# A change to a kernel

A Trainium2 kernel in raw Bass. Each change is traced through the code before it is run; then its result is given, and at the end why.

## The inputs

From the reference program:

~~~python
D_MODEL = 2048
BATCH = 1
SEQ = 512
DEPTH = 2
GRID_W = 64
CTX_LEN = 256
HEAD_DIM = 128
N_Q_HEADS = 12
N_KV_HEADS = 4
GQA_GROUP = N_Q_HEADS // N_KV_HEADS
WINDOW = 128
BLOCK = WINDOW
ATTN_WIDTH = N_Q_HEADS * HEAD_DIM
KV_WIDTH = N_KV_HEADS * HEAD_DIM
FOURIER_WIDTH = D_MODEL - ATTN_WIDTH
FOURIER_GROUPS = 4
FOURIER_GROUP_DIM = FOURIER_WIDTH // FOURIER_GROUPS
MIX0_WIDTH = ATTN_WIDTH + FOURIER_WIDTH
SPLIT0 = (ATTN_WIDTH, ATTN_WIDTH + KV_WIDTH, ATTN_WIDTH + 2 * KV_WIDTH,
          ATTN_WIDTH + 2 * KV_WIDTH + FOURIER_WIDTH)
IN0_WIDTH = ATTN_WIDTH + 2 * KV_WIDTH + FOURIER_WIDTH + MIX0_WIDTH
POOL_WINDOWS = (2, 4, 8, 16)
POOL_GROUPS = len(POOL_WINDOWS)
POOL_WIDTH = D_MODEL
POOL_GROUP_DIM = POOL_WIDTH // POOL_GROUPS
IN1_WIDTH = 2 * POOL_WIDTH
ROPE_BASE = 10000.0
ROPE_PAIRS_PER_AXIS = HEAD_DIM // 4
RMS_EPS = 1e-6
kernel_name = "hybrid_swa_fourier_pool_prefix_dit"
_drawn_inputs = setup_inputs
def setup_inputs(seed: int = 0) -> dict:
    key = jax.random.key(seed)
    ks = jax.random.split(key, 20)
    D = D_MODEL
    nrm = jax.random.normal
    f32 = jnp.float32
    return {
        "x": nrm(ks[0], (BATCH, SEQ, D), f32),
        "c": nrm(ks[1], (BATCH, D), f32),
        "ctx": nrm(ks[2], (BATCH, CTX_LEN, D), f32),
        "c_ctx": nrm(ks[3], (D,), f32),
        "l0_norm": 1.0 + 0.1 * nrm(ks[4], (D,), f32),
        "l0_w_mod": nrm(ks[5], (D, 3 * D), f32) * (0.5 * D ** -0.5),
        "l0_b_mod": 0.02 * nrm(ks[6], (3 * D,), f32),
        "l0_w_in": nrm(ks[7], (D, IN0_WIDTH), f32) * D ** -0.5,
        "l0_sink": nrm(ks[8], (N_Q_HEADS,), f32),
        "l0_w_f": nrm(ks[9], (FOURIER_GROUPS, FOURIER_GROUP_DIM, FOURIER_GROUP_DIM), f32) * FOURIER_GROUP_DIM ** -0.5,
        "l0_w_out": nrm(ks[10], (MIX0_WIDTH, D), f32) * MIX0_WIDTH ** -0.5,
        "l1_norm": 1.0 + 0.1 * nrm(ks[11], (D,), f32),
        "l1_w_mod": nrm(ks[12], (D, 3 * D), f32) * (0.5 * D ** -0.5),
        "l1_b_mod": 0.02 * nrm(ks[13], (3 * D,), f32),
        "l1_w_in": nrm(ks[14], (D, IN1_WIDTH), f32) * D ** -0.5,
        "l1_w_grp": nrm(ks[15], (POOL_GROUPS, POOL_GROUP_DIM, POOL_GROUP_DIM), f32) * POOL_GROUP_DIM ** -0.5,
        "l1_scale": 1.0 + 0.1 * nrm(ks[16], (POOL_WIDTH,), f32),
        "l1_w_out": nrm(ks[17], (POOL_WIDTH, D), f32) * POOL_WIDTH ** -0.5,
        "final_norm": 1.0 + 0.1 * nrm(ks[18], (D,), f32),
    }
def setup_inputs(seed=0):
    import zlib
    import numpy as np
    out = dict(_drawn_inputs(seed))
    spreads = {}
    factors = {'ctx': 4.68,
     'l0_norm': 4.558,
     'l0_b_mod': 7.149,
     'l0_sink': 8.0,
     'l1_b_mod': 4.23,
     'l1_scale': 15.145,
     'l1_norm': 3.361}
    for name, (base, spread) in spreads.items():
        noise = np.random.default_rng([zlib.crc32(name.encode()), seed]).standard_normal(out[name].shape)
        drawn = base * np.exp(spread * noise) if base else spread * noise
        out[name] = __import__('jax').numpy.asarray(drawn.astype(out[name].dtype))
    for name, factor in factors.items():
        out[name] = (out[name] * factor).astype(out[name].dtype)
    return out
~~~

## The kernel

This version passes the check below. Parts that the changes do not touch are left out, as marked.

~~~python
from contextlib import ExitStack
import numpy as np
import concourse.bass as bass
from concourse import mybir
P = 128
D = 2048
SEQ = 512
CTX = 256
KT = D // P
GROUP = 4
QUADRANT = P // 4
COLS = GROUP * P
# ... lines 13 to 20 left out
PAD = 8
WIDE = SEQ + 2 * PAD
# ... lines 23 to 42 left out
H_X, H_MIX0, H_L1, H_MIX1 = starts(2 * KT, KT, KT)
# ... lines 44 to 48 left out
V_C, V_BM0, V_BMB, V_G0, V_G1, V_GF, V_LS, V_SINK, V_END = starts(
# ... lines 50 to 56 left out
class Chain:
    def __init__(self, eng, sem):
        self.eng, self.sem, self.base, self.n = eng, sem, 0, 0
    def link(self, ins):
        self.n += 1
        ins.then_inc(self.sem, 1)
        self.eng.wait_ge(self.sem, self.base + self.n)
    def loop(self, i, per, first=0):
        self.before, self.per = self.n, per
# ... lines 66 to 102 left out
QUARTER = HALF // 2
COSINE_TILES = 3
FT_COLS = (QUARTER + 1, QUARTER + 1, QUARTER, QUARTER, QUARTER - 1)
FT_TILES = len(FT_COLS)
*FT_FROM, TURN_COLS = starts(*FT_COLS)
_, C_ODD, S_ODD, S_EVEN, _ = starts(QUARTER + 1, QUARTER, QUARTER, QUARTER - 1)
FT_INTO = (0, 0, C_ODD, S_ODD, S_EVEN)
def build(nc, mod0, weights, modb, cond_in, xT, ctxT, vectors, wf, ident_in, masks_in, rope_in, dft_tok_in,
          dft_ch_in, edges_in, outT):
    with ExitStack() as whole:
        def sb(name, shape, dt, scope=whole):
            return scope.enter_context(nc.sbuf_tensor(name, shape, dt))
        def sem(name):
            return whole.enter_context(nc.semaphore(name))
        raw = sb("raw", [P, RAW_SLOTS, 2, COLS], F32)
        w_hi = sb("w_hi", [P, 2, 2, COLS], F32R)
        w_lo = sb("w_lo", [P, 2, 2, COLS], F32R)
        h_hi = sb("h_hi", [P, KT, SEQ], F32R)
        h_lo = sb("h_lo", [P, KT, SEQ], F32R)
        main = sb("main", [P, KT, SEQ], F32)
        tmp = sb("tmp", [P, 2, WIDE], F32)
        scratch = sb("scratch", [P, SEQ], F32)
        vec = sb("vec", [P, V_END], F32)
        ones_r = sb("ones_r", [P, P], F32R)
# ... lines 127 to 137 stand in the diff
        cond_row = sb("cond_row", [P, D], F32)
        rope = sb("rope", [P, 2, SEQ], F32)
        modacc = sb("modacc", [P, 2, GROUP], F32)
        modsum = sb("modsum", [P, GROUP], F32)
        tok_stat = sb("tok_stat", [P, 2, BLOCKS], F32)
        kv_cols = 2 * (SEQ + CTX) * KV_HEADS + 2 * SEQ
        with ExitStack() as s:
            kvmem = sb("kvmem", [P, kv_cols], F32, s)
            with ExitStack() as z:
                hc_hi = sb("hc_hi", [P, KT, CTX], F32R, z)
                hc_lo = sb("hc_lo", [P, KT, CTX], F32R, z)
            with ExitStack() as z:
                dft_tok = sb("dft_tok", [P, TURN_COLS], F32, z)
                folded = sb("folded", [P, FG, 2, HALF + 1], F32, z)
                quarters = sb("quarters", [P, FG, 4, QUARTER], F32, z)
                dft_ch = sb("dft_ch", [P, 2, P], F32, z)
                wf_sb = sb("wf_sb", [P, FG, P], F32, z)
                mixer = sb("mixer", [P, FG, 2 * P], F32, z)
                half_ft = sb("half_ft", [P, 2, FT_TILES, P], F32, z)
            with ExitStack() as z:
                pt_hi = sb("pt_hi", [P, 5, GQA * P], F32R, z)
                pt_lo = sb("pt_lo", [P, 5, GQA * P], F32R, z)
                q_hi = sb("q_hi", [P, 2, GQA, P], F32R, z)
                q_lo = sb("q_lo", [P, 2, GQA, P], F32R, z)
                k_hi = sb("k_hi", [P, SEQ + CTX], F32R, z)
                k_lo = sb("k_lo", [P, SEQ + CTX], F32R, z)
                v_hi = sb("v_hi", [P, BLOCKS + CTX_TILES, P], F32R, z)
                v_lo = sb("v_lo", [P, BLOCKS + CTX_TILES, P], F32R, z)
            with ExitStack() as z:
                pooled = sb("pooled", [P, KT, SEQ], F32, z)
        with ExitStack() as s:
# ... lines 169 to 204 left out
        last_squares = [tmp[:, 0, 0:SEQ], tmp[:, 1, 0:SEQ], scratch[:], ubuf[:, 1, 0:SEQ]]
# ... lines 206 to 217 left out
        ctx_landed, vec_landed, rope_landed = sem("ctx_landed"), sem("vec_landed"), sem("rope_landed")
        fft_landed, attn_landed, stored = sem("fft_landed"), sem("attn_landed"), sem("stored")
# ... lines 220 to 231 left out
        hi_ready, lo_ready, weights_used = sem("hi_ready"), sem("lo_ready"), sem("weights_used")
        tile_ready, split_hi, split_done = sem("tile_ready"), sem("split_hi"), sem("split_done")
# ... lines 234 to 281 left out
                    sp.dma_start(ctx_t.rearrange("p t n -> p (t n)"), ctxT).then_inc(ctx_landed, 16)
                    sp.dma_start(ctx_eye, ident_in).then_inc(ctx_eye_landed, 16)
            for j in range(RAW_SLOTS):
                sp.wait_ge(mod_used, BATCHES - 3 + j // 2)
                load(weights[HALVES + j], j)
            with sp.Fori(1, (G_END - 1) * HALVES // RAW_SLOTS) as q:
                for j in range(RAW_SLOTS):
                    sp.wait_ge(lo_ready, q * RAW_SLOTS + (HALVES + j + 1 - RAW_SLOTS))
                    load(weights[q * RAW_SLOTS + (HALVES + j)], j)
            late = len(LATE_POOL_TILES)
            for h in range(2):
                first = (0, late)[h]
                for t in range(first, KT, 2):
                    sp.wait_ge(out_ready, h * KT + t + 2 - first)
                    sp.dma_start(outT[h, t // 2], finals[:, h, t:t + 2].rearrange("p t n -> p (t n)")).then_inc(stored, 16)
            sp.wait_ge(stored, 16 * (KT - late // 2))
        @block.gpsimd
        def _(pool):
            def load(src, slot):
                pool.dma_start(modchunk[:, slot], src).then_inc(chunk_landed[slot], 16)
            def load_keys(u):
                pool.wait_ge(lo_ready, u)
                pool.dma_start(key_raw.rearrange("p a n -> p (a n)"), weights[u]).then_inc(key_landed, 16)
            pool.wait_ge(mod_used, BY_TILES * GROUP + 1)
# ... lines 306 to 315 stand in the diff
                load(modb[j], j)
            with pool.Fori(1, M_END * HALVES // 2) as q:
                for j in range(2):
                    pool.wait_ge(acc_step, q * 2 + (j - 1))
                    load(modb[q * 2 + j], j)
            pool.wait_ge(root_copied, 1)
            for t in LATE_POOL_TILES:
                nc.gpsimd.tensor_tensor(finals[:, 1, t], main[:, t, halves[1]], rstd[:, halves[1]],
                                        ALU.mult).then_inc(pool_out, 1)
        @block.scalar
        def _(act):
            def hi(n, j, grp=0, free=True):
                if isinstance(n, int) and n == G_K and j < HALVES:
                    landed, first = (first_key_landed, 0) if j < BY_TILES else (key_landed, BY_TILES)
                    act.wait_ge(landed, (j + 1 - first) * 16)
                    src = key_raw
                else:
                    act.wait_ge(raw_landed[j % RAW_SLOTS], (n * 2 + (j // RAW_SLOTS - 1 + RAW_LANDINGS)) * 16)
                    src = raw[:, j % RAW_SLOTS]
                if grp is None:
                    act.wait_ge(p_used, 2 * (j - 2) + 2)
                elif free and j <= HALVES:
                    act.wait_ge(weights_used, (n - grp) * (HALVES - 1) + (j - 1))
                nc.scalar.copy(w_hi[:, j % 2], src).then_inc(hi_ready, 1)
# ... lines 340 to 350 left out
            def root(k, dst):
                act.wait_ge(var_ready, k)
                nc.scalar.activation(dst, dst, ACT.Sqrt).then_inc(rstd_ready, 1)
            def split(index, x, dst, bias=None):
                act.wait_ge(tile_ready, index + 1 - (KT if index >= H_L1 else 0))
                if bias is None:
                    ins = nc.scalar.copy(dst, x)
                else:
                    ins = nc.scalar.activation(dst, x, ACT.Identity, bias=bias)
                ins.then_inc(split_hi, 1)
            def group(n, b, evac=None, ctx_banks=None, side=None, grp=0, begun=False):
                for s in range(HALVES - 1):
                    if s or not begun:
                        hi(n, s + 2, grp=grp)
                    if side:
                        side(s)
                if evac:
                    for m in range(GROUP):
                        act.wait_ge(bank_done, b * GROUP + m + 1)
                        nc.scalar.copy(evac(m), ps[:, BANKS[b][m]]).then_inc(bank_free, 1)
                else:
                    act.wait_ge(bank_done, (b + 1) * GROUP)
                if ctx_banks:
                    act.wait_ge(cbank_done, ctx_banks)
# ... lines 375 to 381 stand in the diff
                    t = 2 * p + r
                    x, dst = ((main[:, t], h_hi[:, t]), (ctx_t[:, t], hc_hi[:, t]))[v]
                    split(H_X + split_at(p, v) + r, x, dst, mod0_v[:, 0, t, v:v + 1])
            for t in range(KT):
                if t % 4 == 0:
                    act.wait_ge(x_landed[t // 4], 16)
                square(t)
            nc.scalar.activation(stat[:, 0, 0:1], vec[:, V_G0:V_G0 + 1], ACT.Sqrt, scale=0.0)
            hi(G_K, 0, free=False)
            root(1, rstd_x)
            split_pair(0, 0)
            for j in range(PAIRS):
                square_context(j)
            act.wait_ge(var_ready, 2)
            nc.scalar.activation(tok_stat[:, 0, 0:CTX_TILES], tok_stat[:, 1, 0:CTX_TILES],
                                 ACT.Sqrt).then_inc(ctx_root_ready, 1)
            split_pair(0, 1)
            nc.scalar.copy(rstd_c, ps[:, 5, 0:CTX]).then_inc(rstd_ready, 1)
            hi(G_K, 1, free=False)
            split_pair(1, 0)
            split_pair(1, 1)
            for p in range(2, PAIRS):
                hi(G_K, p)
                split_pair(p, 0)
                split_pair(p, 1)
            hi(G_K, HALVES)
            for k in range(2):
# ... lines 409 to 413 left out
                nc.scalar.activation(row_tanh, cond_row[:, half], ACT.Tanh, scale=0.5).then_inc(cond_row_tanh, 1)
# ... lines 415 to 436 left out
            def keys_and_first_queries(i):
                piece(k_hi[:, 0:SEQ], keys[:, i])
                piece(k_hi[:, SEQ:], keys_c[:, i])
                piece(q_hi[:, 0], main[:, bass.ds(i * GQA + FG, GQA), 0:P])
# ... lines 441 to 480 left out
            def tanh_bank(b, ready, m):
                act.wait_ge(bank_done, b * GROUP + (m + 1))
                act.wait_ge(tile_ready, ready + (m - 1))
                nc.scalar.activation(tmp[:, m % 2, 0:SEQ], ps[:, m], ACT.Tanh, scale=0.5).then_inc(tanh_done, 1)
# ... lines 485 to 489 left out
            def reload_x(q):
                act.wait_ge(split_done, H_MIX0 + 4 * q + 4)
                act.dma_start(main[:, 4 * q:4 * q + 4].rearrange("p t n -> p (t n)"), xT[q]).then_inc(res_landed, 16)
            def place_sink(i, k):
                width = score_width(k)
                nc.scalar.copy(probs[k % 2][:, width - 1:width],
                               vec[:, bass.ds(i * GQA + (V_SINK + k % GQA), 1)]).then_inc(sink_placed, 1)
# ... lines 497 to 502 left out
            def attention(i, first=False, last=False):
                for k in range(STEPS + 2):
                    if k == 1:
                        piece(v_hi[:, 0:BLOCKS], values[:, :, bass.ds(i * P, P)])
                        piece(v_hi[:, BLOCKS:], values_c[:, :, bass.ds(i * P, P)])
                    if k in QUERY_SLOTS:
# ... lines 509 to 511 left out
                        piece(q_hi[:, n % 2], main[:, bass.ds(i * GQA + FG, GQA), n * P:(n + 1) * P])
# ... lines 513 to 522 left out
                    if first and k == 3 * GROUP - 2:
                        begin_swap(3 * GROUP + (GROUP - 1), 3 * GROUP + (GROUP - 1))
                        swap_rows(main[:, 3 * GROUP + (GROUP - 1)], scratch, range(0, P // 2, 32))
                    elif first and k == 3 * GROUP - 1:
                        swap_rows(main[:, 3 * GROUP + (GROUP - 1)], scratch, range(P // 2, P, 32)).then_inc(swapped, 1)
                    elif first and k % 3 == 1 and k < 3 * GROUP:
                        m = k // 3
                        swap(3 * GROUP + m, main[:, 3 * GROUP + m], scratch, 3 * GROUP + m)
                    if last and k in TILE_SLOTS:
                        for t in (2 * TILE_SLOTS.index(k), 2 * TILE_SLOTS.index(k) + 1):
                            split(H_MIX0 + t, main[:, t], h_hi[:, t])
# ... lines 534 to 555 left out
            for t in range(EARLY, KT):
                split(H_MIX0 + t, main[:, t], h_hi[:, t])
# ... lines 558 to 590 left out
            for g in range(GROUP):
# ... lines 592 to 596 left out
                for m in range(GROUP):
                    t = GROUP * g + m
                    act.wait_ge(p_used, GROUP * (g + 1))
                    nc.scalar.activation(pooled[:, t], ps[:, POOL_BANKS[g][m]], ACT.Identity,
                                         scale=vec[:, V_LS + t:V_LS + t + 1]).then_inc(grp_free, 1)
            def tanh_gate(g, m):
                act.wait_ge(z_ready, g * GROUP + m + 1)
                act.wait_ge(tile_ready, T_MIX1 + g * GROUP + m - 1)
                nc.scalar.activation(tmp[:, m % 2, 0:SEQ], zbuf[m % 2], ACT.Tanh, scale=0.5,
# ... lines 606 to 618 left out
            for i in range(GROUP - 1):
                group(G_O1 + i, B_O1 + i, side=gate_beside(GROUP - 1) if i == 0 else None, grp=1)
                residual_squares(B_O1 + i, SUM_1 + i * GROUP, i * GROUP, range(GROUP if i < GROUP - 2 else 2))
                if i == 0:
                    act.dma_start(eye, ident_in).then_inc(eye_landed, 16)
                    act.wait_ge(squared, SQ_1 + GROUP)
                    for t in LATE_POOL_TILES:
                        nc.scalar.activation(main[:, t], main[:, t], ACT.Identity,
                                             scale=vec[:, V_GF + t:V_GF + t + 1]).then_inc(gained, 1)
# ... lines 628 to 648 left out
                hi(G_END - 1, s + 2, grp=1)
            half_squares(1)
            half_root(1)
            act.wait_ge(root_spread, 3)
            nc.scalar.copy(rstd[:, halves[1]], ps[:, ROOT_BANKS[1], halves[1]]).then_inc(root_copied, 1)
            for k in range(0, len(LATE_POOL_TILES), 2):
                act.wait_ge(pool_out, k + 2)
                act.dma_start(outT[1, k // 2], finals[:, 1, k:k + 2].rearrange("p t n -> p (t n)")).then_inc(pool_stored, 16)
            act.wait_ge(pool_stored, 16 * (len(LATE_POOL_TILES) // 2))
        @block.vector
        def _(dve):
            chain = Chain(dve, own)
            modv_flat = modv[:].rearrange("p a t -> p (a t)")
            def lo(n, j):
                dve.wait_ge(hi_ready, n * HALVES + (j + 1))
                src = key_raw if isinstance(n, int) and n == G_K and j < HALVES else raw[:, j % RAW_SLOTS]
                nc.vector.tensor_tensor(w_lo[:, j % 2], src, w_hi[:, j % 2].bitcast(F32),
                                        ALU.subtract).then_inc(lo_ready, 1)
            def job(cg, j):
                half = j % 2
                dve.wait_ge(chunk_landed[half], (cg * GROUP + (j // 2 + 1)) * 16)
                nc.vector.tensor_tensor_reduce(
                    out=modchunk[:, half], in0=modchunk[:, half], in1=cond_row[:, half * (D // 2):(half + 1) * (D // 2)],
                    scale=0.5, scalar=0.0, op0=ALU.mult, op1=ALU.add,
                    accum_out=modacc[:, half, j // 2:j // 2 + 1]).then_inc(acc_step, 1)
            def reduced(cg):
                dve.wait_ge(acc_step, cg * HALVES + HALVES)
                chain.link(nc.vector.tensor_tensor(modsum[:], modacc[:, 0], modacc[:, 1], ALU.add))
                nc.vector.tensor_tensor(modv_flat[:, bass.ds(cg * GROUP, GROUP)], modsum[:],
                                        vec[:, bass.ds(cg * GROUP + V_BMB, GROUP)], ALU.add).then_inc(modv_ready, 1)
            def set_of_jobs(cg):
                def at(s):
                    job(cg, s)
                    if s == HALVES - 1:
                        reduced(cg)
                return at
            def early_jobs(stage):
                first = sum(sum(counts) for counts in EARLY_JOBS[0:stage])
                def at(s):
                    done = first + sum(EARLY_JOBS[stage][0:s])
                    for f in range(done, done + EARLY_JOBS[stage][s]):
                        cg, j = divmod(f, HALVES)
                        job(cg, j)
                        if j == HALVES - 1:
                            reduced(cg)
                return at
            def group(n, jobs=None, finish=None, side=None, last=False, begun=False):
                for s in range(HALVES - 1 if not last else HALVES - 2):
                    if s or not begun:
                        lo(n, s + 2)
                    if jobs:
                        jobs(s)
                    if side:
                        side(s)
                if jobs:
                    jobs(HALVES - 1)
# ... lines 705 to 708 left out
            def variance(k, sums, dst, n):
# ... lines 710 to 713 left out
                chain.link(nc.vector.tensor_scalar(scratch[:, 0:n], sums, 1.0 / D, EPS, ALU.mult, ALU.add))
                nc.vector.reciprocal(dst, scratch[:, 0:n]).then_inc(var_ready, 1)
# ... lines 716 to 718 left out
            def split(index, x, hi_part, dst, shift=None):
# ... lines 720 to 723 left out
                else:
                    ins = nc.vector.scalar_tensor_tensor(out=dst, in0=x, scalar=shift, in1=h, op0=ALU.add,
                                                         op1=ALU.subtract)
                ins.then_inc(split_done, 1)
            def rotate_part(k, x, t, part):
# ... lines 729 to 731 left out
                elif part == 1:
                    chain.link(nc.vector.tensor_tensor(x, x, rope[:, 0], ALU.mult))
                else:
                    nc.vector.tensor_tensor(x, x, t, ALU.add).then_inc(roped, 1)
# ... lines 736 to 742 left out
            def residual(b, t0, layer_gate):
                for m in range(GROUP):
                    dve.wait_ge(bank_done, b * GROUP + (m + 1))
                    t = t0 + m
                    nc.vector.scalar_tensor_tensor(out=main[:, t], in0=ps[:, BANKS[b][m]],
                                                   scalar=modv[:, layer_gate, t:t + 1], in1=main[:, t], op0=ALU.mult,
                                                   op1=ALU.add).then_inc(bank_free, 1)
            def clear_sum():
                for half in range(2):
                    nc.vector.memset(ssum[:, half * CTX:(half + 1) * CTX], 0.0).then_inc(sq_added, 1)
            def add_squares(index, added, tiles=range(GROUP)):
                for m in tiles:
                    dve.wait_ge(squared, index + (m + 1))
                    dve.wait_ge(sq_added, added + (m + 2))
                    nc.vector.tensor_tensor(ssum, ssum, tmp[:, m % 2, 0:SEQ], ALU.add).then_inc(sq_added, 1)
            def gate_tile(i, m):
                dve.wait_ge(tanh_done, i * GROUP + (m + 1))
                t = tmp[:, m % 2, 0:SEQ]
                nc.vector.scalar_tensor_tensor(out=t, in0=t, scalar=1.0, in1=ps[:, m], op0=ALU.add,
                                               op1=ALU.mult).then_inc(bank_free, 1)
                dve.wait_ge(bank_free, i * GROUP + (B_Z * GROUP + m + 1))
                x = main[:, i * GROUP + m]
                nc.vector.scalar_tensor_tensor(out=x, in0=x, scalar=0.5, in1=t,
                                               op0=ALU.mult, op1=ALU.mult).then_inc(tile_ready, 1)
            nc.vector.memset(ones, 1.0).then_inc(ones_ready, 1)
# ... lines 768 to 774 stand in the diff
            sinks = vec[:, V_SINK:V_END]
            nc.vector.tensor_scalar(sinks, sinks, -1.0, None, ALU.mult).then_inc(sinks_ready, 1)
            for t in range(1, KT):
                dve.wait_ge(squared, t + 1)
                if t > 1:
                    dve.wait_ge(sq_summed, t - 1)
                nc.vector.tensor_tensor(rstd_x, rstd_x, tmp[:, t % 2, 0:SEQ], ALU.add).then_inc(sq_summed, 1)
            dve.wait_ge(tokens_summed, 1)
            variance(1, ps[:, 0], rstd_x, SEQ)
            biases = vec[:, V_BM0:V_BMB].rearrange("p (a t v) -> p a t v", a=2, v=2)
            def modulation(p):
                pair = slice(2 * p, 2 * p + 2)
                dve.wait_ge(mod_used, GROUP * (p + 1))
                chain.link(nc.vector.transpose(mod_turned, ps[:, ROW_BANKS[p % 2], 0:P]))
                turned = mod_turned.rearrange("p (a t q) -> p a t q", a=2, q=QUADRANT)[:, :, :, 0:2]
                nc.vector.tensor_tensor(mod0_v[:, :, pair], turned, biases[:, :, pair], ALU.add).then_inc(mod0_ready, 1)
                dve.wait_ge(mod0_ready, p + 1)
                for v in range(2):
                    ins = nc.vector.scalar_tensor_tensor(out=gain[:, v, pair], in0=mod0_v[:, 1, pair, v], scalar=1.0,
                                                         in1=vec[:, V_G0 + 2 * p:V_G0 + 2 * p + 2], op0=ALU.add,
                                                         op1=ALU.mult)
                chain.link(ins)
            def split_pair(p, v):
                x, rstd_v, hi_part, lo_part = ((main, rstd_x, h_hi, h_lo), (ctx_t, rstd_c, hc_hi, hc_lo))[v]
# ... lines 799 to 804 left out
                for r in range(2):
                    t = 2 * p + r
                    split(H_X + split_at(p, v) + r, x[:, t], hi_part[:, t], lo_part[:, t], mod0_v[:, 0, t, v:v + 1])
# ... lines 808 to 811 left out
            for j in range(1, PAIRS):
# ... lines 813 to 815 left out
                nc.vector.tensor_tensor(sum_c, sum_c, context_square(j), ALU.add).then_inc(ctx_added, 1)
            dve.wait_ge(tokens_summed, 2)
            chain.link(nc.vector.tensor_scalar(tok_stat[:, 0, 0:CTX_TILES], ps[:, 5, 0:CTX_TILES], 1.0 / D, EPS,
                                               ALU.mult, ALU.add))
# ... lines 820 to 831 left out
            for k in range(2):
                half = slice(k * (D // 2), (k + 1) * (D // 2))
                dve.wait_ge(cond_row_tanh, k + 1)
                nc.vector.scalar_tensor_tensor(out=cond_row[:, half], in0=row_tanh, scalar=1.0,
                                               in1=cond_row[:, half], op0=ALU.add,
# ... lines 837 to 846 left out
            def fold(g):
                two = slice(g, g + 2)
                dve.wait_ge(bank_free, B_F * GROUP + g + 2)
                nc.vector.tensor_copy(folded[:, two, 0, 0:HALF + 1:HALF], main[:, two, 0:HALF + 1:HALF])
                near, far = main[:, two, 1:HALF], main[:, two, SEQ - 1:HALF:-1]
                nc.vector.tensor_tensor(folded[:, two, 0, 1:HALF], near, far, ALU.add)
                chain.link(nc.vector.tensor_tensor(folded[:, two, 1, 1:HALF], near, far, ALU.subtract))
                even, odd = folded[:, two, 0], folded[:, two, 1]
                near, far = even[:, :, 0:QUARTER], even[:, :, HALF:QUARTER:-1]
                nc.vector.tensor_tensor(quarters[:, two, 0], near, far, ALU.add)
                nc.vector.tensor_tensor(quarters[:, two, 1], near, far, ALU.subtract)
                nc.vector.tensor_tensor(quarters[:, two, 2], odd[:, :, 1:QUARTER + 1], odd[:, :, HALF - 1:QUARTER - 1:-1], ALU.add)
                nc.vector.tensor_tensor(quarters[:, two, 3], odd[:, :, 0:QUARTER], odd[:, :, HALF:QUARTER:-1],
                                        ALU.subtract).then_inc(fold_ready, 1)
            def fourier_beside(s):
                if s == 0:
                    fold(2)
                g = s - FFT_SLOT - 1
                if 0 <= g < FG:
                    dve.wait_ge(odd_ready, g + 1)
                    out, sines = ps[:, 2 + g % 2], tmp[:, g % 2]
                    cosine, sine = out[:, 1:QUARTER], sines[:, S_EVEN - S_ODD:SEQ - S_ODD]
                    nc.vector.tensor_tensor(main[:, g, 2:HALF:2], cosine, sine, ALU.subtract)
                    nc.vector.tensor_tensor(main[:, g, SEQ - 2:HALF:-2], cosine, sine, ALU.add)
                    cosine, sine = out[:, C_ODD:S_ODD], sines[:, 0:QUARTER]
                    nc.vector.tensor_tensor(main[:, g, 1:HALF:2], cosine, sine, ALU.subtract)
# ... lines 873 to 879 stand in the diff
            nc.vector.memset(folded[:, :, 1, 0:HALF + 1:HALF], 0.0)
            fold(0)
            group(G_Q, early_jobs(2), side=fourier_beside)
            group(G_Q + 1, early_jobs(3), side=rotate_beside(GROUP, lambda m: main[:, GROUP + m]))
            def piece(count, dst, src, hi_part):
                dve.wait_ge(piece_hi, count)
                nc.vector.tensor_tensor(dst, src, hi_part.bitcast(F32), ALU.subtract).then_inc(piece_ready, 1)
            def keys_and_first_queries(i):
                piece(i * PIECES + 1, k_lo[:, 0:SEQ], keys[:, i], k_hi[:, 0:SEQ])
                piece(i * PIECES + 2, k_lo[:, SEQ:], keys_c[:, i], k_hi[:, SEQ:])
                piece(i * PIECES + 3, q_lo[:, 0], main[:, bass.ds(i * GQA + FG, GQA), 0:P], q_hi[:, 0])
            def before_attention(s):
                rotate_beside(2 * GROUP, lambda m: main[:, 2 * GROUP + m])(s)
                if s == GROUP + 1:
                    keys_and_first_queries(0)
            group(G_Q + 2, early_jobs(4), side=before_attention)
            def maximum(i, k):
                par, last, n = k % 2, score_width(k) - 1, k // GQA
                masked, raw_scores = probs[par][:, 0:last], ps_flat[:, S_END - last:S_END]
                if n < BLOCKS - 1:
                    mask = masks[:].rearrange("p a n -> p (a n)")[:, (n == 0) * P:(n == 0) * P + last]
                else:
                    mask = masks[:].rearrange("p (b a) n -> p b (a n)", b=2)[:, :, 0:2 * P]
                    masked, raw_scores = (s.rearrange("p (b n) -> p b n", b=2) for s in (masked, raw_scores))
# ... lines 904 to 906 left out
                nc.vector.tensor_tensor_reduce(
                    out=masked, in0=raw_scores, in1=mask, scale=-SCALE, scalar=probs[par][:, last:last + 1],
                    op0=ALU.add, op1=ALU.min, accum_out=stat[:, 1, par:par + 1]).then_inc(negmax_ready, 1)
            def probabilities(i, k):
                par = k % 2
                dve.wait_ge(exp_done, i * STEPS + (k + 1))
                chain.link(nc.vector.reciprocal(stat[:, 3, par:par + 1], stat[:, 2, par:par + 1]))
                p = probs[par][:, 0:score_width(k) - 1]
                nc.vector.tensor_scalar(p, p, stat[:, 3, par:par + 1], None, ALU.mult).then_inc(probs_ready, 1)
            def attention(i, first=False, last=False):
                for k in range(STEPS + 2):
                    if k in BLOCK_SLOTS:
                        n = BLOCK_SLOTS.index(k)
                        dve.wait_ge(pv_done, i * BLOCKS + (n + 1))
                        nc.vector.tensor_scalar(main[:, bass.ds(i * GQA + FG, GQA), n * P:(n + 1) * P],
# ... lines 922 to 925 left out
                    if k in QUERY_SLOTS:
                        n = QUERY_SLOTS.index(k) + 1
                        piece(i * PIECES + (5 + n), q_lo[:, n % 2],
                              main[:, bass.ds(i * GQA + FG, GQA), n * P:(n + 1) * P], q_hi[:, n % 2])
# ... lines 930 to 937 left out
                    if k == 1:
                        piece(i * PIECES + 4, v_lo[:, 0:BLOCKS], values[:, :, bass.ds(i * P, P)], v_hi[:, 0:BLOCKS])
                        piece(i * PIECES + 5, v_lo[:, BLOCKS:], values_c[:, :, bass.ds(i * P, P)], v_hi[:, BLOCKS:])
                    if k in UNIT_SLOTS:
                        s = UNIT_SLOTS.index(k)
                        if s < HALVES - 2 or last:
                            lo(i + G_Z, s + 2)
                    if last and k in TILE_SLOTS:
                        for t in (2 * TILE_SLOTS.index(k), 2 * TILE_SLOTS.index(k) + 1):
                            split(H_MIX0 + t, main[:, t], h_hi[:, t], h_lo[:, t])
                    if first and 2 <= k:
                        m, part = divmod(k - 2, 3)
                        for turn in ((0,), (1, 2), ())[part]:
                            rotate_part(3 * GROUP + m, main[:, 3 * GROUP + m], scratch[:], turn)
                    if k == STEPS and not last:
                        keys_and_first_queries(i + 1)
                        dve.wait_ge(y_done, i * BLOCKS + (BLOCKS - 1))
                        gate_tile(i, 0)
                    if k == STEPS + 1 and not last:
                        gate_tile(i, 1)
                        lo(i + G_Z, HALVES)
                dve.wait_ge(y_done, i * BLOCKS + BLOCKS)
                if last:
                    lo(i + G_Z, HALVES + 1)
                    for m in range(GROUP):
                        gate_tile(i, m)
                else:
                    gate_tile(i, 2)
                    maximum(i + 1, 0)
# ... lines 967 to 973 stand in the diff
                attention(i)
            chain.end(KV_HEADS - 2)
            attention(KV_HEADS - 1, last=True)
            lo(G_O, 2)
            for t in range(EARLY, KT):
                split(H_MIX0 + t, main[:, t], h_hi[:, t], h_lo[:, t])
            def scaled_lo(t):
                dve.wait_ge(split_hi, H_L1 + t + 1)
                nc.vector.scalar_tensor_tensor(out=h_lo[:, t], in0=main[:, t], scalar=gain[:, 2, t:t + 1],
                                               in1=h_hi[:, t].bitcast(F32), op0=ALU.mult,
                                               op1=ALU.subtract).then_inc(split_done, 1)
            def clear_beside(s):
                if s == HALVES - 2:
                    clear_sum()
                    dve.wait_ge(res_landed, 16 * 4)
            def scale_beside(s):
                if 2 * s < EARLY:
                    scaled_lo(2 * s)
                    scaled_lo(2 * s + 1)
            for i in range(GROUP):
                if i == 0:
                    dve.wait_ge(modv_ready, GROUP)
                if i == GROUP - 1:
                    dve.wait_ge(modv_ready, M_SCALE)
                    nc.vector.scalar_tensor_tensor(out=gain[:, 2], in0=modv[:, 1], scalar=1.0, in1=vec[:, V_G1:V_GF],
                                                   op0=ALU.add, op1=ALU.mult).then_inc(gain_ready, 1)
                    nc.vector.tensor_scalar(vec[:, V_LS:V_SINK], vec[:, V_LS:V_SINK], 0.5, None, ALU.mult)
# ... lines 1001 to 1005 left out
            def open_pool():
                variance(3, ps[:, 0], rstd[:], SEQ)
                for m in range(GROUP):
                    pads = ubuf[:, m].rearrange("p (a b) -> p a b", b=PAD)[:, 0:WIDE // PAD:WIDE // PAD - 1]
                    nc.vector.memset(pads, 0.0).then_inc(ubuf_free, 1)
            def normed_banks(g):
                for m in range(GROUP):
                    dve.wait_ge(bank_done, (B_U + g) * GROUP + m + 1)
                    nc.vector.tensor_tensor(ubuf[:, m, PAD:PAD + SEQ], ps[:, BANKS[B_U + g][m]], rstd[:],
                                            ALU.mult).then_inc(bank_free, 1)
            def pool_tile(g, m):
# ... lines 1017 to 1022 left out
                while step < w:
                    size -= step
                    chain.link(nc.vector.tensor_tensor(tmp[:, buf, 0:size], src[:, 0:size],
                                                       src[:, step:step + size], ALU.add))
                    src, step, buf = tmp[:, buf], 2 * step, 1 - buf
                win = src[:, PAD - w // 2:PAD - w // 2 + SEQ]
                ends = win.rearrange("p (a b) -> p a b", b=PAD)[:, 0:SEQ // PAD:SEQ // PAD - 1]
                chain.link(nc.vector.tensor_tensor(ends, ends, edges[:, g], ALU.mult))
                nc.vector.scalar_tensor_tensor(out=pooled[:, t], in0=win, scalar=1.0 / w, in1=ubuf[:, m, PAD:PAD + SEQ],
# ... lines 1032 to 1054 left out
            def bias_job(g, j):
                for r in range(2):
# ... lines 1057 to 1061 left out
                    if kt:
                        dve.wait_ge(bias_step, g * KT + kt)
                        ins = nc.vector.scalar_tensor_tensor(out=bias_acc[g % 2], in0=raw[:, j % RAW_SLOTS, r],
                                                             scalar=shift, in1=bias_acc[g % 2],
                                                             op0=ALU.mult, op1=ALU.add)
# ... lines 1067 to 1086 left out
            def gate_pooled(g, m):
                t = g * GROUP + m
                chain.link(nc.vector.scalar_tensor_tensor(out=pooled[:, t], in0=zbuf[m % 2],
                                                          scalar=zbias[:, 0, m:m + 1], in1=pooled[:, t],
                                                          op0=ALU.add, op1=ALU.mult))
                dve.wait_ge(tanh_done, KT + t + 1)
                nc.vector.scalar_tensor_tensor(out=pooled[:, t], in0=tmp[:, m % 2, 0:SEQ], scalar=1.0,
                                               in1=pooled[:, t], op0=ALU.add, op1=ALU.mult).then_inc(tile_ready, 1)
# ... lines 1095 to 1130 left out
            def half_residual(h, m):
                dve.wait_ge(bank_done, (B_O1 + 3 + h) * GROUP + (2 * (m // 2) + 2, m + 1)[h])
                t = EARLY + m
                nc.vector.scalar_tensor_tensor(out=main[:, t, halves[h]], in0=half_banks[h][m],
                                               scalar=modv[:, 3, t:t + 1], in1=main[:, t, halves[h]], op0=ALU.mult,
                                               op1=ALU.add).then_inc(bank_free, 1)
# ... lines 1137 to 1139 left out
            def half_variance(h):
                dve.wait_ge(tok_summed, h + 1)
                cols = slice(2 * h, 2 * h + 2)
                chain.link(nc.vector.tensor_scalar(tok_stat[:, 0, cols], ps[:, TOK_BANK, cols], 1.0 / D, EPS,
                                                   ALU.mult, ALU.add))
                nc.vector.reciprocal(tok_stat[:, 1, cols], tok_stat[:, 0, cols]).then_inc(tok_ready, 1)
            def half_outputs(h, tiles):
                dve.wait_ge(root_spread, h + 1)
                dve.wait_ge(gained, len(LATE_POOL_TILES))
                for t in tiles:
# ... lines 1150 to 1152 left out
                    else:
                        ins = nc.vector.scalar_tensor_tensor(out=finals[:, h, t], in0=x, scalar=vec[:, V_GF + t:V_GF + t + 1],
# ... lines 1155 to 1172 left out
            for m in range(1, GROUP):
                dve.wait_ge(squared, SQ_1 + EARLY + m + 1)
                ins = nc.vector.tensor_tensor(last_squares[0][:, halves[0]], last_squares[0][:, halves[0]],
                                              last_squares[m][:, halves[0]], ALU.add)
                if m < GROUP - 1:
                    chain.link(ins)
# ... lines 1179 to 1184 left out
        def _(pe):
# ... lines 1186 to 1217 left out
            def group(n, b, split_base=None, beside=None):
                for s in range(HALVES):
                    if split_base is not None:
                        pe.wait_ge(split_done, split_base + 2 * s + 2)
# ... lines 1222 to 1265 left out
            def key_chunk(index):
# ... lines 1267 to 1271 left out
                if u < BY_TILES:
                    if m % 2 == 0:
                        pe.wait_ge(split_done, split_at(u, 0) + m // 2 + 1)
                    unit_part(u, m // 2, m % 2)
                    return
                if m == 0:
                    pe.wait_ge(split_done, split_at(u, 0) + 2)
# ... lines 1279 to 1281 left out
            def context_chunk(index):
                u, m = divmod(index, GROUP)
                if m == 0:
                    pe.wait_ge(split_done, split_at(u, 1) + 2)
# ... lines 1286 to 1338 left out
                            ins = mm(ps[:, 4 + g // 2, at:at + P], dft_ch[:, c], wf_sb[:, g], c == 0 and g % 2 == 0, True)
                        ins.then_inc(mixer_done, 1)
            def fourier_beside(s):
                f, g = s - FFT_SLOT - 1, s - FFT_SLOT
                if 0 <= f < FG:
                    pe.wait_ge(ft_ready, f + 1)
                    if f >= 2:
                        pe.wait_ge(fft_free, f - 1)
                    out = ps[:, 2 + f % 2]
                    for t in range(FT_TILES):
                        ins = mm(out[:, FT_INTO[t]:FT_INTO[t] + FT_COLS[t]], half_ft[:, f % 2, t],
                                 dft_tok[:, FT_FROM[t]:FT_FROM[t] + FT_COLS[t]], t == 0, t == FT_TILES - 1)
                    ins.then_inc(fft_done, 1)
                if 0 <= g < FG:
                    if g == 0:
                        pe.wait_ge(bank_free, (B_F + 1) * GROUP)
                    pe.wait_ge(fold_ready, g // 2 + 1)
                    tokens = [quarters[:, g, 0], folded[:, g, 0, QUARTER:HALF]] + [quarters[:, g, i] for i in range(1, 4)]
                    for i, part in enumerate(tokens):
                        mix = mixer[:, g, 0:P] if i < COSINE_TILES else mixer[:, g, P:]
                        ins = mm(ps_flat[:, i * P:(i + 1) * P], part, mix, i % 4 == 0, True)
                    ins.then_inc(ft_done, 1)
            pe.wait_ge(mixer_ready, FG)
            group(G_Q, B_Q, beside=fourier_beside)
# ... lines 1363 to 1369 stand in the diff
                if j == 0:
                    pe.wait_ge(piece_ready, i * PIECES + (PIECES_BEFORE if n == 0 else 5 + n))
                if k:
                    pe.wait_ge(negmax_ready, i * STEPS + k)
                qh, ql = q_hi[:, n % 2, j], q_lo[:, n % 2, j]
                at, window, past = 512 - (end - first) * P, slice(first * P, end * P), slice(SEQ, SEQ + CTX)
                three(ps[:, 4, at:512], qh, ql, k_hi[:, window], k_lo[:, window], True, True)
                three(ps[:, 5, 0:CTX], qh, ql, k_hi[:, past], k_lo[:, past], True, True).then_inc(scores_done, 1)
            def turn(i, k):
                pe.wait_ge(probs_ready, i * STEPS + (k + 1))
                if k and k % GQA == 0:
                    pe.wait_ge(y_done, i * BLOCKS + k // GQA)
                for t in range(score_width(k) // P):
                    ins = nc.tensor.transpose(ps_flat[:, 6 * 512 + t * P:6 * 512 + (t + 1) * P],
                                              probs[k % 2][:, t * P:(t + 1) * P], ident)
                ins.then_inc(turned, 1)
            def attend(i, n):
                first, end = block_tiles(n)
                tiles = list(range(first, end)) + [BLOCKS, BLOCKS + 1]
                pe.wait_ge(pt_ready, i * STEPS + GQA * (n + 1))
                if n == 0:
                    pe.wait_ge(piece_ready, i * PIECES + 5)
                for c, t in enumerate(tiles):
                    ins = three(ps[:, 7, P:512], v_hi[:, t], v_lo[:, t], pt_hi[:, c], pt_lo[:, c], c == 0,
# ... lines 1394 to 1422 left out
            for i in range(GROUP):
                group(G_O + i, B_O + i, H_MIX0)
# ... lines 1425 to 1537 left out
def constants():
# ... lines 1539 to 1541 left out
    before, same, after = np.where(k >= q, 0.0, MASKED), np.zeros((P, P)), np.where(k <= q, 0.0, MASKED)
# ... lines 1543 to 1555 left out
    edges = np.ones((GROUP, 2, PAD))
    for g, w in enumerate(POOL_WINDOWS):
        for e, first in enumerate((0, SEQ - PAD)):
            for c in range(PAD):
                t = first + c
                edges[g, e, c] = w / (min(t - w // 2 + w, SEQ) - max(t - w // 2, 0))
    f32 = np.float32
    return {
        "ident": np.eye(P, dtype=f32),
        "masks": masks.astype(bf16), "rope": rope_tables(), "dft_tok": dft_tok.astype(f32),
        "dft_ch": dft_ch.astype(f32), "edges": np.broadcast_to(edges, (P,) + edges.shape).astype(f32),
    }
def layouts(x, c, ctx, c_ctx, l0_norm, l0_w_mod, l0_b_mod, l0_w_in, l0_sink, l0_w_f, l0_w_out,
# ... lines 1569 to 1578 left out
    cond = np.stack([per_partition(c[0]), per_partition(c_ctx)], axis=2).reshape(P, -1)
# ... lines 1580 to 1584 left out
    vectors = np.concatenate([
        cond, np.repeat(b0[:, 0:2 * KT], 2, axis=1), b0[:, 2 * KT:], per_partition(l1_b_mod[scale_first]),
        per_partition(l0_norm), per_partition(l1_norm), per_partition(final_norm), per_partition(l1_scale.reshape(GROUP, D // GROUP)[list(down)].reshape(D)), sink,
    ], axis=1)
    return {
# ... lines 1590 to 1592 left out
        "cond": np.broadcast_to(c[0], (P, D)),
# ... lines 1594 to 1611 left out
~~~

## The check

Each version is built for the chip and then run in the instruction-level simulator with its race detector on. The run must end, and the outputs must be finite and agree with the reference within bounds. A version can fail by a data race, a semaphore race, a deadlock, NaN or inf, wrong values, a read of memory that it has not written, or a refusal by the build. The simulator fills memory that was never written with NaN and refuses most reads of bytes that still belong to an earlier tile.

## Change 1, to the kernel above

~~~diff
--- before.py
+++ after.py
@@ -127,11 +127,11 @@
         ones = ones_r[:].bitcast(F32)
         masks = sb("masks", [P, MASK_TILES, P], BF16)
         cond = sb("cond", [P, KT, 2], F32)
-        cond_t = sb("cond_t", [P, KT, 2], F32)
+        cond_t = scratch[:, 0:2 * KT].rearrange("p (t v) -> p t v", v=2)
         mod0_v = sb("mod0_v", [P, 2, KT, 2], F32)
         modv = sb("modv", [P, 4, KT], F32)
         gain = sb("gain", [P, 3, KT], F32)
-        edges = sb("edges", [P, GROUP, 2, PAD], F32)
+        edges = mod0_v[:].rearrange("p a t v -> p (a t v)").rearrange("p (g e c) -> p g e c", g=GROUP, e=2)
         stat = sb("stat", [P, 4, 2], F32)
         zbias = sb("zbias", [P, 2, GROUP], F32)
         modchunk = sb("modchunk", [P, 2, D // 2], F32)
@@ -306,10 +306,10 @@
             for u in range(BY_TILES, HALVES):
                 load_keys(u)
             pool.dma_start(rope[:], rope_in).then_inc(rope_landed, 16)
-            pool.dma_start(edges[:], edges_in).then_inc(rope_landed, 16)
             pool.wait_ge(mod_used, BATCHES)
             pool.dma_start(cond_row[:], cond_in).then_inc(cond_row_landed, 16)
             pool.wait_ge(lo_ready, HALVES)
+            pool.dma_start(edges, edges_in).then_inc(attn_landed, 16)
             pool.dma_start(ident, ident_in).then_inc(attn_landed, 16)
             pool.dma_start(masks[:].rearrange("p a n -> p (a n)"), masks_in).then_inc(attn_landed, 16)
             for j in range(2):
@@ -375,7 +375,7 @@
                 hi(n, HALVES + 1)
             act.dma_start(vec[:], vectors).then_inc(vec_landed, 16)
             act.wait_ge(vec_landed, 16)
-            nc.scalar.activation(cond_t[:].rearrange("p t v -> p (t v)"), vec[:, V_C:V_BM0], ACT.Tanh,
+            nc.scalar.activation(scratch[:, 0:2 * KT], vec[:, V_C:V_BM0], ACT.Tanh,
                                  scale=0.5).then_inc(cond_tanh, 1)
             def split_pair(p, v):
                 for r in range(2):
@@ -768,7 +768,7 @@
             nc.vector.memset(cond_cols, 0.0)
             dve.wait_ge(cond_tanh, 1)
             c_in = vec[:, V_C:V_BM0].rearrange("p (t v) -> p t v", v=2)
-            chain.link(nc.vector.scalar_tensor_tensor(out=cond[:], in0=cond_t[:], scalar=1.0, in1=c_in,
+            chain.link(nc.vector.scalar_tensor_tensor(out=cond[:], in0=cond_t, scalar=1.0, in1=c_in,
                                                       op0=ALU.add, op1=ALU.mult))
             chain.link(nc.vector.tensor_scalar(cond[:], cond[:], 0.5, None, ALU.mult))
             nc.vector.tensor_copy(cond_cols[:, :, 0:2], cond[:]).then_inc(cond_ready, 1)
@@ -873,7 +873,7 @@
                     nc.vector.tensor_tensor(main[:, g, SEQ - 1:HALF:-2], cosine, sine, ALU.add).then_inc(fft_free, 1)
             finish_keys()
             lo(G_K, HALVES + 1)
-            dve.wait_ge(rope_landed, 32)
+            dve.wait_ge(rope_landed, 16)
             dve.wait_ge(cond_row_ready, 2)
             group(G_V, early_jobs(0), finish_values, side=rotate_beside(0, lambda m: keys[:, m]))
             group(G_F, early_jobs(1))
@@ -967,7 +967,7 @@
                     gate_tile(i, 3)
                     probabilities(i + 1, 0)
                     lo(i + G_Z, HALVES + 1)
-            dve.wait_ge(attn_landed, 32)
+            dve.wait_ge(attn_landed, 48)
             attention(0, first=True)
             with dve.Fori(1, KV_HEADS - 1) as i:
                 chain.loop(i, STEPS, first=1)
@@ -1363,7 +1363,7 @@
             pe.wait_ge(fft_free, FG)
             group(G_Q + 1, B_Q + 1)
             group(G_Q + 2, B_Q + 2)
-            pe.wait_ge(attn_landed, 32)
+            pe.wait_ge(attn_landed, 48)
             def scores(i, k):
                 n, j = divmod(k, GQA)
                 first, end = block_tiles(n)
~~~

### Trace

1. The hunks in order.
- Hunk 1: `cond_t` becomes the view `scratch[:, 0:32]`. `edges` becomes a view of all of `mod0_v`, [P, 2, 16, 2] regrouped as [P, 4, 2, 8].
- Hunk 2: the GpSimd DMA of `edges` moves from behind the `rope` load (semaphore `rope_landed`) to behind `pool.wait_ge(lo_ready, HALVES)` (semaphore `attn_landed`).
- Hunk 3: the ScalarE Tanh writes `scratch[:, 0:32]`.
- Hunk 4: VectorE reads that view as `in0`.
- Hunk 5: the `rope_landed` wait falls from 32 to 16.
- Hunks 6 and 7: the VectorE and TensorE waits on `attn_landed` rise from 32 to 48.

2. Shapes and operands. `mod0_v` holds 2·16·2 = 64 fp32 per partition; `edges` needs GROUP·2·PAD = 4·2·8 = 64, and c = 64/8 = 8 = PAD. The view is contiguous, so the DMA writes 256 bytes per partition with no cast. `scratch[:, 0:32]` is fp32 in SBUF starting at partition 0, as `vec` does, so the two SBUF inputs of the VectorE op share a quadrant. SBUF use shrinks by two tensors.

3. Semaphore counts. `rope_landed` now gets one DMA, 16, and the printed wait asks for 16. `attn_landed` gets `edges`, `ident` and `masks`, 3·16 = 48, and both waits ask for the full 48. The Trainium skill, DMA: Bandwidth & Descriptors, warns that with DMAs sharing a semaphore only the full count means landed; no partial count is waited on in the printed lines. The read `tensor_tensor(ends, ends, edges[:, g], ...)` in `pool_tile` follows `dve.wait_ge(attn_landed, 48)` on the same queue, so the readers of `edges` are covered.

4. The `scratch` alias. ScalarE writes columns 0 to 31 and increments `cond_tanh`. VectorE runs `dve.wait_ge(cond_tanh, 1)`, reads them, and `chain.link` waits on `own` for that read to complete. Can the next writer overtake the read? The next printed writer is `variance(1, ...)`, `tensor_scalar(scratch[:, 0:n], ...)`, later on VectorE and behind that chain wait. Later ScalarE uses (`swap(..., scratch, ...)`, `last_squares`) come behind waits such as `act.wait_ge(var_ready, k)`, which VectorE raises after the chain wait. This alias holds.

5. The `mod0_v` alias: who writes and reads it. VectorE writes it in `modulation(p)` and reads it there for `gain`. ScalarE reads `mod0_v[:, 0, t, v:v + 1]` as the bias in `split`. VectorE reads the same column as the scalar `shift` in its `split`, whose instruction increments `split_done`. The new DMA must come after the last of these reads. Its last guard is `pool.wait_ge(lo_ready, HALVES)`. Earlier Pool waits are `lo_ready` below HALVES in `load_keys` and those on `mod_used` up to BATCHES, which TensorE raises before the modulation results of the last pair are even formed.

6. Values of the constants. HALVES is not printed. `group` waits `split_done >= split_base + 2*s + 2` for s in range(HALVES), which covers KT = 16 tiles, so HALVES = 8. Pairs `2*p + r` cover 16 tiles, so PAIRS = 8. `load_keys(u)` waits `lo_ready >= u` before overwriting `key_raw`, which needs lo(G_K, u−1) to be the u-th increment; hence G_K = 0. `lo_ready = 8` therefore means lo(0, 7) has completed, and `lo` waits `hi_ready >= n*HALVES + j + 1 = 8`, the completion of hi(0, 7).

7. The ScalarE loop by hand.
- `hi(G_K, 0)` gives `hi_ready` 1, then `split_pair(0, 0)`, `split_pair(0, 1)`.
- `hi(G_K, 1)` gives 2, then `split_pair(1, 0)`, `split_pair(1, 1)`.
- p = 2: hi gives 3, then splits of tiles 4, 5. p = 4: hi gives 5, then tiles 8, 9.
- p = 7: `hi(G_K, 7)` gives 8, and only afterwards `split_pair(7, 0)` and `split_pair(7, 1)` read `mod0_v[:, 0, 14:16, 0:2]`.
So `hi_ready = 8` is raised before the four last bias reads are issued. It carries no order over them.

8. Can VectorE order close the gap? It would need lo(G_K, 7) to stand after the VectorE `split_pair(7, 1)`. The placement of the calls lies in lines left out, so the TensorE side is tested instead. The weights go through `w_hi[:, j % 2]` and `w_lo[:, j % 2]`, and `key_chunk` waits for `split_done >= split_at(u, 0) + 2` for unit u. Even if lo(0, 7) stood last, the wait in lines 720 to 723 is not printed and cannot be counted on. More decisive is completion: `lo` waits on `hi_ready` only. It has no printed wait on `split_done` and no `chain.link`. The Trainium skill, VectorE: DVE Perf Modes, notes that an instruction not held may start before earlier ones finish, and the increment is attached to `lo` alone. No printed line ties `lo_ready >= 8` to the completion of the splits of pair 7, on either engine.

9. What the DMA hits. `mod0_v[:, 0, t, v]` is flat element 2t + v; tiles 14 and 15 are elements 28 to 31, bytes 112 to 127, which is `edges[:, 1, 1, 4:8]`. The DMA writes all 64 elements. If `modulation(7)` also stands after lo(0, 7), its writes to elements 28 to 31 and 60 to 63 are unordered against the DMA as well, and would overwrite the landed edge factors.

10. Do the neighbours on the Pool queue give comfort? The `ident` and `masks` loads sit behind the same `lo_ready >= 8` wait, but they fill different buffers; that says nothing about `mod0_v`. A wait that would cover the reads, `split_done >= H_MIX0` = 32 or `lo_ready >= HALVES + 1` (hi(G_K, 8) follows the last ScalarE split in the queue), is not in the changed lines. The following `load(modb[j], j)` calls come after the DMA and add nothing.

11. Removed waits. The move drops no wait; `edges` no longer counts in `rope_landed`, and step 3 shows the later wait covers it. No new cycle arises: the DMA waits only on a count the Pool queue already waited for, and the 48 is reachable before attention starts.

12. Weighing. Counts, shapes and the `scratch` alias close. The remaining fault is the DMA into `mod0_v`, released by lo(0, 7), while ScalarE still has the bias reads of `split_pair(7, 0)` and `split_pair(7, 1)` behind `hi(G_K, 7)`, and VectorE has its matching scalar reads. The missing order is a property of the semaphore graph, so the detector should see it whatever the timing, ahead of any wrong values. The doubt is the unprinted VectorE order, which might put lo(0, 7) behind those splits. The forecast is a data race on `mod0_v`.

Verdict before the run: it fails with a data race (chance of passing: 20 in 100).

### Result

The version failed with a data race.

~~~text
RaceCondition: Single-core race (core 0)
WRITE(mod0_v) without proper synchronization with prior op READ(mod0_v) which is DVE instruction #131, but this WRITE is only synchronized with DVE instructions through #130. The current op is SDMA packets on SWDGE queue 0 (qPoolDynamic) engines 0,1,2,3,4,5,6,7,8,9,10,11,12,13,14,15 (#8 on engine 0).
Prior Instruction I-2264 : DVE TensorScalarPtr wait:S[split_hi]>=29 out=[dt.float32r@h_lo_set+7168:[[8192, 128], [1, 512]]] in=[dt.float32@main_set+7168:[[8192, 128], [1, 512]], dt.float32@mod0_v_set+28:[[64, 128], [1, 1]], dt.float32@h_hi_set+7168:[[8192, 128], [1, 512]]] op0=AluOpType.add reverse0=False op1=AluOpType.subtract reverse1=False apply_transpose=False is_tensor_scalar_addr=False is_scalar_tensor_tensor=True is_tensor_tensor_scan=False negate_second_output=False  update:S[split_done]++1
Current Instruction I-256 :  PL DMACopy wait:S[lo_ready]>=8 out=[dt.float32@mod0_v_set:[[64, 128], [1, 64]]] in=[dt.float32@in_edges_set:[[64, 128], [1, 64]]] queue=qPoolDynamic mode=Copy oob_is_err=True cce_op=AluOpType.bypass single_packet=False ant_dge_precooked=False  update:S[attn_landed]+=16
~~~

## Trying a fix

Step 8 found this. DVE #131, waiting `split_hi` 29, reads `mod0_v` element 28 (tile 14); `lo_ready` 8 orders the `edges` DMA only through #130. The DMA needs `split_done` 32, `H_MIX0`, which covers every VectorE split and, through `split_hi`, ScalarE's bias reads.

~~~diff
--- before.py
+++ after.py
@@ -310,4 +310,5 @@
             pool.dma_start(cond_row[:], cond_in).then_inc(cond_row_landed, 16)
             pool.wait_ge(lo_ready, HALVES)
+            pool.wait_ge(split_done, H_MIX0)
             pool.dma_start(edges, edges_in).then_inc(attn_landed, 16)
             pool.dma_start(ident, ident_in).then_inc(attn_landed, 16)
~~~

The 32 splits of `main` and `ctx_t` are the last printed users of `mod0_v`, so the full `split_done` count orders the write after all of them. Later increments come from the same VectorE queue, after the counted ones. The `modb` loads now also wait, but their first `job` stands in `group(G_V)`, after the splits, so no cycle shows. The remaining risk is an unprinted use of `mod0_v` or `scratch`. Chance of passing: 90 in 100.

The patched version passed the check.

The run confirms that the race on `mod0_v` is gone and the check found no other fault behind it; the patched version was not run on a chip. The patch cures the fault and keeps both aliases. The `ident`, `masks` and `modb` loads now also wait for the splits, though only the `edges` DMA needs that wait; the wait and the `edges` DMA could stand below the `masks` load, which was not run and would still hold the `modb` loads. Cover of ScalarE through `split_hi` rests partly on left-out lines.

## Why change 1 failed

The rule comes from the code and the message: a write into reused bytes must be ordered after their last reader and last writer on each engine. Before the change `edges` had its own tensor, so the early DMA had no earlier reader to wait for. That each VectorE split follows the ScalarE split with the same bias is likely, as the other splits' waits are left out.

The harm is not only the checker's: the Trainium skill, Trainium Architecture — The Big Picture, calls unsynchronised access to the same memory a real hazard. On a chip the splits of tiles 14 and 15 could take edge factors as their shift (not run).

The trace in hindsight. Steps 5 to 7 pointed at it, though the VectorE order decided the reported pair. Step 6 inferred HALVES = 8 from a loop; the wait printed in the message confirms it. Step 8 rested on left-out lines; the failing run settles that doubt. Its claim that completion is more decisive than queue order is not borne out: the message counts the write as synchronized with all DVE instructions up to one point, so the place of the read after that point made the fault. Step 9's element range holds; for its `modulation(7)` doubt the message reports no such pair, and the added wait covers it, as those splits consume its output. Step 10 named the wait that the patched version adds; its alternative `lo_ready >= HALVES + 1` was not run, and the step argues it for the ScalarE reads only. Step 12 put the ScalarE reads first; the message names the VectorE read. The pass agrees with steps 3 and 4, on the counts and the `scratch` alias.

To carry over. When a DMA destination is aliased onto a tensor with earlier users, list the last read and the last write on each engine and check that the wait before the DMA can be met only once they are complete. The wait may count them directly or count work that is ordered after them; an instruction that stands before them in its queue does not serve.
